# A change to a kernel

A Trainium2 kernel in raw Bass. Each change is traced through the code before it is run; then its result is given, and at the end why.

## The inputs

From the reference program:

~~~python
D_MODEL = 2048
BATCH = 1
SEQ = 512
DEPTH = 1
N_MIXERS = 3
GRID_W = 64
BRANCH_W = D_MODEL
NORM_EPS = 1e-6
POOL_WINDOWS = (2, 4, 8, 16)
N_POOL_GROUPS = 4
POOL_GROUP_DIM = BRANCH_W // N_POOL_GROUPS
GLA_HEADS = 4
GLA_KEY_W = D_MODEL // 2
GLA_VAL_W = BRANCH_W
GLA_DK = GLA_KEY_W // GLA_HEADS
GLA_DV = GLA_VAL_W // GLA_HEADS
GLA_LOWRANK = 16
GLA_TAU = 16.0
GLA_CHUNK = 64
ATTN_HEAD_DIM = 128
ATTN_HEADS = BRANCH_W // ATTN_HEAD_DIM
ATTN_KV_HEADS = 4
ATTN_GROUP = ATTN_HEADS // ATTN_KV_HEADS
ATTN_Q_W = ATTN_HEADS * ATTN_HEAD_DIM
ATTN_KV_W = ATTN_KV_HEADS * ATTN_HEAD_DIM
ATTN_BLOCK = 128
ROPE_AXIS_DIM = ATTN_HEAD_DIM // 2
ROPE_THETA = 10000.0
HEAD_DIM = 64
A_Q_HEADS = 12
A_KV_HEADS = 4
A_GROUP = A_Q_HEADS // A_KV_HEADS
WINDOW = 128
BLOCK = 128
B_HEADS = 12
C_HEADS = 4
C_HEAD_DIM = 128
MEM_TOKENS = 256
N_BRANCHES = 3
A_WIDTH = A_Q_HEADS * HEAD_DIM
A_KV_WIDTH = A_KV_HEADS * HEAD_DIM
B_WIDTH = B_HEADS * HEAD_DIM
C_WIDTH = C_HEADS * C_HEAD_DIM
def setup_inputs(seed=0):
    out = dict(first_inputs(seed))
    for name, value in second_inputs(seed + 1).items():
        if name != "x":
            out[name + "_2"] = value
    return out
def setup_inputs(seed=0):
    import zlib
    import numpy as np
    out = dict(_drawn_inputs(seed))
    spreads = {}
    factors = {'b_mod': 4.053,
     'pool_scale': 2.941,
     'norm_gain_2': 8.0,
     'mem_norm_gain_2': 8.0,
     'q_gain_a_2': 8.0,
     'k_gain_a_2': 8.0,
     'sinks_a_2': 200.0,
     'q_gain_b_2': 8.0,
     'k_gain_b_2': 8.0,
     'q_gain_c_2': 8.0,
     'k_gain_c_2': 8.0}
    for name, (base, spread) in spreads.items():
        noise = np.random.default_rng([zlib.crc32(name.encode()), seed]).standard_normal(out[name].shape)
        drawn = base * np.exp(spread * noise) if base else spread * noise
        out[name] = __import__('jax').numpy.asarray(drawn.astype(out[name].dtype))
    for name, factor in factors.items():
        out[name] = (out[name] * factor).astype(out[name].dtype)
    return out
~~~

## The kernel

This version passes the check below. Parts that the changes do not touch are left out, as marked.

~~~python
from contextlib import ExitStack, contextmanager
import numpy as np
import concourse.bass as bass
from concourse import mybir
F32 = mybir.dt.float32
F32R = mybir.dt.float32r
ACT = mybir.ActivationFunctionType
ALU = mybir.AluOpType
P = 128
D = 2048
T = 512
KT = D // P
# ... lines 13 to 16 left out
ROW = T + 2 * PAD
HEAD = 64
GROUPS = 3
HEADS_A, HEADS_B, HEADS_C = 12, 12, 4
EPS = 1e-6
# ... lines 22 to 71 left out
class At:
# ... lines 73 to 86 left out
    def value(self):
        return self.c if self.i is None else self.i.register * self.k + self.c
    def lowest(self):
        return self.c if self.i is None else self.i.first * self.k + self.c
    def positive(self):
        assert self.i is None or self.lowest() > 0
        return self.lowest() > 0
    def pick(self, size=1):
        return slice(self.c, self.c + size) if self.i is None else bass.ds(self.value(), size)
ONE = 1
def program(nc, stream, wmod, cvec, xT, memT, cols_in, const_in, dist_in, x_store, c_store, mkv_store, sig_store, silu_store, out):
    ctx = ExitStack()
    with ctx:
        def sem(name):
            return ctx.enter_context(nc.semaphore(name))
        KB = 1024
# ... lines 103 to 118 left out
        pw_lo = [sb(f"pw_lo{n}", [P, 8 * P], F32R, at_w + at * KB) for n, at in enumerate((4, 16, 20))]
        x1 = sb("x1", [P, 2, KT, T], F32R, at_x1)
        x2 = sb("x2", [P, 2, KT, T], F32R, at_x2)
        x1_hi, x1_lo = x1[:, 0, :, :], x1[:, 1, :, :]
        x2_hi, x2_lo = x2[:, 0, :, :], x2[:, 1, :, :]
        x3 = sb("x3", [P, KT, T], F32, at_x3)
        s1_0, a11, a12, s3, a22, s2_s4, s1_1, s1_2 = [
            sb(f"factor_{name}", [P, 8 * P], F32, at_x3 + 4 * KB * n) for n, name in
            enumerate(("s1_0", "a11", "a12", "s3", "a22", "s2_s4", "s1_1", "s1_2"))]
        s1 = [s1_0, s1_1, s1_2]
        cat = [at_const]
        def keep(name, shape, dt, size):
            at = cat[0]
            cat[0] += (size + 31) // 32 * 32
            assert cat[0] <= at_scratch
            return sb(name, shape, dt, at)
        ident = keep("ident", [P, P], F32, 512)
        ones = keep("ones", [P, P], F32, 512)
        blocks = keep("blocks", [P, P], F32, 512)
        edges = keep("edges", [P, 4, 2 * PAD], F32, 256)
        slopes = keep("slopes", [P, HEADS_A], F32, 48)
        causal = keep("causal", [P, P], F32, 512)
        cols = keep("cols", [P, NCOLS], F32, 4 * NCOLS)
        mod = keep("mod", [P, 3 * KT], F32, 4 * 3 * KT)
        hn_g = keep("hn_g", [P, KT], F32, 4 * KT)
        g_sq = keep("g_sq", [P, KT], F32, 4 * KT)
        mod_part = keep("mod_part", [P, 4], F32, 16)
        neg_max = keep("neg_max", [P, 8], F32, 32)
        den = keep("den", [P, 8], F32, 32)
        rden = keep("rden", [P, 8], F32, 32)
        sink_exp = keep("sink_exp", [P, 8], F32, 32)
# ... lines 150 to 155 stand in the diff
                return cols[:, a:b]
            return cols[:, (n + a).pick()] if isinstance(n, At) else cols[:, a + n:a + n + 1]
        tmp = sb("tmp", [P, 2, T], F32, at_scratch)
        var = sb("var", [P, T], F32, at_scratch + 4 * KB)
        rs = sb("rs", [P, T], F32, at_scratch + 6 * KB)
        rs_sq = sb("rs_sq", [P, T], F32, at_scratch + 8 * KB)
        urow = sb("urow", [P, ROW], F32, at_scratch + 4 * KB)
        wsum = [sb(f"wsum{n}", [P, ROW], F32, at_scratch + 4 * KB + (n + 1) * 4 * ROW) for n in range(2)]
        at_upper = at_scratch + 4 * KB + 3 * 4 * ROW
        r_x = sb("r_x", [P, T], F32, at_upper)
        sig0 = sb("sig0", [P, T], F32, at_upper)
        turn = [sb("turn0", [P, T], F32, at_scratch + 2 * KB), sb("turn1", [P, T], F32, at_upper)]
        c_rows = sb("c_rows", [P, D], F32, at_upper + 2 * KB)
        sq_a = sb("sq_a", [P, T], F32, at_upper)
        sq_b = sb("sq_b", [P, T], F32, at_scratch + 4 * KB)
        sum_a = sb("sum_a", [P, T], F32, at_scratch + 6 * KB)
        sum_b = sb("sum_b", [P, T], F32, at_scratch + 8 * KB)
        r_one = sb("r_one", [P, T], F32, at_upper + 8 * KB)
        r_both = sb("r_both", [P, T], F32, at_upper + 6 * KB)
        x_in = sb("x_in", [P, 2, T], F32, at_scratch)
        gate_sig = sb("gate_sig", [P, 3, T], F32, at_upper)
        sig_back = [gate_sig, sb("sig_back1", [P, 3, T], F32, at_scratch)]
        part = [sb("part0", [P, T], F32, at_upper + 6 * KB), sb("part1", [P, T], F32, at_scratch + 8 * KB)]
        first_term = sb("first_term", [P, T], F32, at_upper)
        second_sum = sb("second_sum", [P, T], F32, at_scratch)
        fifth_term = sb("fifth_term", [P, T], F32, at_scratch + 8 * KB)
        logits = [sb(f"logits{n}", [P, T], F32, at_upper + 2 * KB * (n + 1)) for n in range(2)]
        x_prime = sb("x_prime", [P, T], F32, at_scratch + 6 * KB)
        x_back = sb("x_back", [P, 2, T], F32, at_upper + 2 * KB)
        result = sb("result", [P, 2, T], F32, at_scratch + 2 * KB)
        at_mod = [at_x2, at_x2 + 8 * KB, at_x2 + 16 * KB, at_x2 + 24 * KB, at_x2 + 48 * KB, at_x2 + 56 * KB,
# ... lines 187 to 218 left out
        bank = [ctx.enter_context(nc.psum_tensor(f"bank{n}", [P, T], F32)) for n in range(8)]
# ... lines 220 to 223 left out
        misc = bank[7]
# ... lines 225 to 237 left out
        var_ready, rs_ready = sem("var_ready"), sem("rs_ready")
# ... lines 239 to 247 left out
        msrc_ready, misc_full, misc_free = sem("msrc_ready"), sem("misc_full"), sem("misc_free")
# ... lines 249 to 285 left out
        from_one = [*acc_free, ctx_free, misc_free, misc_full, pv_done, *result_stored,
# ... lines 287 to 298 left out
        def split_hi(act, t):
            s = t + 3
            act.drain()
            if s.i is None and s.c >= TOTAL:
# ... lines 303 to 312 left out
        def split_lo(dve, t):
            s = t + 3
            dve.drain()
            if s.i is None and s.c >= TOTAL:
# ... lines 317 to 319 left out
            nc.vector.tensor_tensor(w_lo[:, q, :], raw_quarter(s), w_hi[:, q, :].bitcast(F32),
                                    ALU.subtract).then_inc(lo_ready, 1)
        def tile_products(bank_ap, q, k, x_hi, x_lo, kx, start, stop, tokens=T):
            hi, lo = w_hi[:, q, k * P:(k + 1) * P], w_lo[:, q, k * P:(k + 1) * P]
            nc.tensor.matmul(bank_ap[:, :tokens], hi, x_hi[:, kx, :], start=start, stop=False)
            nc.tensor.matmul(bank_ap[:, :tokens], hi, x_lo[:, kx, :], start=False, stop=False)
            return nc.tensor.matmul(bank_ap[:, :tokens], lo, x_hi[:, kx, :], start=False, stop=stop)
        def panel(pe, g, r, x_hi, x_lo, between=None, tokens=T, ready=None):
            pe.wait_ge(acc_free[r.parity()], (r.half() + ONE).value())
            for q in range(4):
                if between and q in between:
                    between[q]()
                if ready is not None:
                    pe.wait_ge(ready, 4 * (q + 1))
                t = g.times(4) + q
                pe.wait_ge(lo_ready, (t + 1).value())
                for k in range(4):
                    mm = tile_products(acc[r.parity()], q, k, x_hi, x_lo, 4 * q + k, q == 0 and k == 0,
                                       q == 3 and k == 3, tokens)
                mm.then_inc(w_used, 1)
        class Factor:
            def __init__(self, l, i=None):
                self.n = At(l, 21, i)
                self.pair = At(l // 7, 3, i)
                self.o, self.j, self.slot = l % 7, l // 7 % 3, l % 3
            def ahead(self, count):
                l = self.n.c + count
                if self.n.i is None and (l >= PRODUCTS + 7 * OUT_PAIRS or self.n.c < PRODUCTS <= l):
                    return None
                return Factor(l, self.n.i)
        def block_in_stream(pair, row, column):
            return stream[(pair.times(2) + (PANELS + row)).pick(), :, column * 8 * P:(column + 1) * 8 * P].rearrange(
                "a p n -> p (a n)")
        def rstd_guess(act, width, m):
            act.wait_ge(var_ready, (m + 1).value())
            nc.scalar.activation(rs[:, :width], var[:, :width], ACT.Ln)
            act.drain()
# ... lines 357 to 362 stand in the diff
            dve.drain()
            nc.vector.scalar_tensor_tensor(dst, rs_sq[:, :width], 1.5, rs[:, :width], ALU.add, ALU.mult)
            dve.drain()
        def tile(x, n):
            return x[:, n.pick(), :].rearrange("p a t -> p (a t)")
        LEN = {"b": [P * (n + 1) for n in range(NB)], "a": [P] + [2 * P] * (NB - 1), "c": [MEM] * NB}
        KEY0 = {"b": [0] * NB, "a": [0] + [P * n for n in range(NB - 1)], "c": [0] * NB}
        OFF = {kind: [sum(LEN[kind][:n]) for n in range(NB)] for kind in LEN}
        def rows_of(kind, slot):
            return slice(0, P) if kind == "c" else slice(HEAD * slot, HEAD * slot + HEAD)
        class Attention:
            def __init__(self, kind, job, keys):
                self.kind, self.job, self.keys = kind, job, keys
                self.heads = 1 if kind == "c" else 2
                self.head = At(job.c + 12, job.k, job.i) if kind == "c" else job.times(2)
                self.done = self.head + self.heads
                self.pairs = 2 * self.heads
                self.base = self.head.times(4)
                self.tile = job + {"a": -6, "b": 6, "c": 0}[kind]
        def block_of(kind, k):
            if kind == "c":
                return 0, k
            return k % 2, NB - 1 - k // 2
        def attend_bank(k):
            return attend[k % 4]
        READS, COPIES = 2, 4
        def together(at, beat, first):
            return [p for p in range(at.pairs) if first + p // 2 * 2 == beat] if at else []
        YZ = [9, 10, *range(9), *range(11, KT)]
        class Window:
            def __init__(self, g, r, first, prev=None, prev_n=None, misc_n=None, rs_n=None, out_n=None,
# ... lines 394 to 398 left out
                self.norms = norms if norms is not None else [] if first == "gate" else [first]
                self.panels = panels
            def norm_at(self, beat, panel_beat):
                n = (beat - panel_beat) // 4
                if (beat - panel_beat) % 4 or not 0 <= n < len(self.norms):
                    return None
                return self.norms[n], self.r + n, self.rs_n + n, None if self.misc_n is None else self.misc_n + ((self.prev == "v") + n)
        def pe_scores(pe, at, p):
# ... lines 407 to 412 left out
            for k in (2 * p, 2 * p + 1):
                slot, n = block_of(at.kind, k)
                rows, width, k0 = rows_of(at.kind, slot), LEN[at.kind][n], KEY0[at.kind][n]
# ... lines 416 to 419 left out
                nc.tensor.matmul(attend_bank(k)[:, :width], q_t[rows, n * P:(n + 1) * P],
                                 k_t[rows, k0:k0 + width], start=True, stop=True).then_inc(score_full, 1)
# ... lines 422 to 433 left out
        def pe_values(pe, at):
            pe.wait_ge(ctx_free, (at.job + ONE).value())
# ... lines 436 to 452 left out
        def pe_squares(pe, source, weights, width, m):
            pe.wait_ge(msrc_ready, (m + 1).value())
            pe.wait_ge(misc_free, (m + ONE).value())
            nc.tensor.matmul(misc[:, :width], weights[:, :], source[:, :width], start=True, stop=True).then_inc(misc_full, 1)
        def pe_split_squares(pe, weights, m):
            pe.wait_ge(msrc_ready, (m + 1).value())
            pe.wait_ge(misc_free, (m + ONE).value())
            nc.tensor.matmul(misc[:, :], weights[:, :], square_hi[:, :], start=True, stop=False)
            nc.tensor.matmul(misc[:, :], weights[:, :], square_lo[:, :], start=False, stop=True).then_inc(misc_full, 1)
        def pe_turn_values(pe, source, width, m):
            pe.wait_ge(msrc_ready, (m + 1).value())
            pe.wait_ge(misc_free, (m + ONE).value())
            for kb in range(width // P):
                mm = nc.tensor.transpose(misc[:, kb * P:(kb + 1) * P], source[:, kb * P:(kb + 1) * P], ident[:, :])
            mm.then_inc(misc_full, 1)
        def pe_window(pe, w):
            at = w.attention
            def before(beat):
# ... lines 471 to 478 left out
                norm = w.norm_at(beat, 6)
                if norm:
                    pe_split_squares(pe, ones_r if norm[0] == "qc" else blocks_r, norm[3])
# ... lines 482 to 487 left out
        def act_exp(act, at, p):
            for k in (2 * p, 2 * p + 1):
# ... lines 490 to 492 left out
                nc.scalar.activation(seg, seg, ACT.Exp, bias=neg_max[:, k:k + 1], scale=-1.0,
                                     accum_out=den[:, k:k + 1]).then_inc(exp_done, 1)
                if at.kind == "a":
                    nc.scalar.activation(sink_exp[:, k:k + 1], neg_max[:, k:k + 1], ACT.Exp,
                                         bias=sink_col[:, slot:slot + 1]).then_inc(sink_done, 1)
        def act_turned(act, at, p):
            if p == 0:
                act.wait_ge(pv_done, (at.head + ONE).value())
            for k in (2 * p, 2 * p + 1):
                slot, n = block_of(at.kind, k)
                act.wait_ge(turned_full, (at.base + (k + 1)).value())
                o, width = OFF[at.kind][n], LEN[at.kind][n]
                nc.scalar.activation(probs_t[:, slot, o:o + width], attend_bank(k)[:, :width], ACT.Copy).then_inc(turned_copied, 1)
        def act_window(act, w):
            at = w.attention
            for s in range(4 * w.panels):
                t = w.t + s
                split_hi(act, t)
                if s == 0 and w.prev == "z":
                    act.wait_ge(z_made, (w.prev_n + 1).value())
                    nc.scalar.activation(z_exp[:, :], z_t[:, :], ACT.Exp, scale=-1.0).then_inc(z_exp_ready, 1)
                if s == 0 and w.extra:
                    w.extra()
                for p in together(at, s, 1):
                    act_exp(act, at, p)
                norm = w.norm_at(s, 4)
                if norm:
                    act.wait_ge(plain_ready, (norm[2] - 7).value())
                    act.wait_ge(misc_full, (norm[3] + ONE).value())
                    nc.scalar.activation(square_hi[:, :], plain[:, :], ACT.Square).then_inc(square_hi_ready, 1)
                if s == 4 and w.first == "gate":
                    act_gate(act, 0, w.out_n)
                if s in (1, 2) and w.first == "gate":
                    nc.scalar.activation(x2_hi[:, YZ[s - 1], :], x3[:, YZ[s - 1], :], ACT.Copy).then_inc(yz_hi, 1)
                for p in together(at, s, 5):
# ... lines 528 to 534 stand in the diff
        def dve_gate(dve, r, t, b):
            dve.wait_ge(w_used, t.value())
            nc.vector.tensor_tensor(gate_sig[:, b, :], acc[r.parity()][:, :], r_both[:, :], ALU.mult).then_inc(gate_made, 1)
            dve.drain().then_inc(acc_free[r.parity()], 1)
        def dve_mask(dve, at, p):
            n = block_of("b", 2 * p)[1]
            for slot in range(2):
                if p == 0:
                    dve.wait_ge(job_loaded[slot], (at.job + 1).times(32 - 16 * slot).value())
                seg = neg_c[:, slot, n * P:(n + 1) * P]
                nc.vector.tensor_tensor(seg, seg, causal[:, :], ALU.add)
        def dve_scores(dve, at, p):
            dve.drain()
            for k in (2 * p, 2 * p + 1):
                slot, n = block_of(at.kind, k)
                width = LEN[at.kind][n]
                dve.wait_ge(score_full, (at.base + (k + 1)).value())
                if at.kind == "a":
                    bias, most = bias_a[:, slot, 2 * P - width:], neg_sink[:, slot:slot + 1]
                else:
                    bias, most = (neg_c[:, slot, :width] if at.kind == "b" else zero_c[:, :]), 3e38
                nc.vector.memset(arrived[:, k:k + 1], 0.0)
                nc.vector.tensor_tensor_reduce(
                    out=probs[:, slot, OFF[at.kind][n]:OFF[at.kind][n] + width], in0=attend_bank(k)[:, :width], in1=bias,
                    scale=-1.0, scalar=most, op0=ALU.add, op1=ALU.min, accum_out=neg_max[:, k:k + 1]).then_inc(score_read, 1)
        def dve_denominator(dve, at, p):
            dve.wait_ge(exp_done, (at.base + (2 * p + 2)).value())
            seg = slice(2 * p, 2 * p + 2)
            if at.kind == "a":
                dve.wait_ge(sink_done, (at.base + (2 * p + 2 - 48)).value())
                nc.vector.tensor_tensor(den[:, seg], den[:, seg], sink_exp[:, seg], ALU.add)
# ... lines 566 to 572 left out
        def norms_end(dve):
            rstd_newton(dve, rs[:, :], T, At(7))
            nc.vector.tensor_tensor(r_both[:, :], rs[:, :], r_one[:, :], ALU.mult)
            dve.drain()
        def forget_sum(dve, step):
# ... lines 578 to 580 left out
            ins = nc.vector.tensor_tensor(b[:HEADS_B, n:], a[:HEADS_B, n:], a[:HEADS_B, :T - n], ALU.add)
# ... lines 582 to 584 left out
        def dve_context(dve, at):
            dve.drain()
            dve.wait_ge(pv_done, (at.done + ONE).value())
# ... lines 588 to 593 left out
        def dve_window(dve, w):
            at = w.attention
            before = acc[(w.r - 1).parity()]
            for s in range(4 * w.panels):
# ... lines 598 to 604 left out
                if s == 0 and w.before is not None:
# ... lines 606 to 608 left out
                if s == 0 and w.prev == "v":
                    dve.wait_ge(w_used, t.value())
                    dve.wait_ge(misc_full, (w.misc_n + ONE).value())
# ... lines 612 to 623 left out
                norm = w.norm_at(s, 4)
                if norm:
                    dve.wait_ge(w_used, t.value())
                    nc.vector.tensor_tensor(plain[:, :], acc[norm[1].parity()][:, :], r_both[:, :], ALU.mult).then_inc(plain_ready, 1)
                    dve.drain().then_inc(acc_free[norm[1].parity()], 1)
                    nc.vector.tensor_tensor(msrc[:, :], plain[:, :], plain[:, :], ALU.mult)
                    dve.drain()
                    dve.wait_ge(square_hi_ready, (norm[2] - 7).value())
                    nc.vector.tensor_tensor(square_lo[:, :], msrc[:, :], square_hi[:, :].bitcast(F32),
                                            ALU.subtract).then_inc(msrc_ready, 1)
                if s == 4 and w.first == "gate":
                    dve_gate(dve, w.r, t, 0)
                if s in (4, 5) and w.first == "gate":
                    yz_low(dve, s - 4)
                if at and 2 <= s < 2 + at.pairs:
                    dve_denominator(dve, at, s - 2)
                if at and at.kind == "b":
                    for p in together(at, s, 0)[:1]:
                        if s > 0:
                            dve.drain()
                        dve_mask(dve, at, p)
                if s == 3 and w.prev == "v":
                    dve.wait_ge(misc_full, (w.misc_n + 1 + ONE).value())
                    nc.vector.tensor_copy(v_n[:, :, :].rearrange("p b d -> p (b d)"), misc[:, :]).then_inc(v_ready, 1)
                    dve.drain().then_inc(misc_free, 1)
                if s == 2 and w.prev == "z":
                    dve.wait_ge(z_exp_ready, (w.prev_n + 1).value())
                    nc.vector.tensor_scalar(z_exp[:, :], z_exp[:, :], 1.0, None, ALU.add)
                    dve.drain()
                if s == 5 and w.biased is not None:
                    for slot in range(2):
                        n = (w.biased - 6).times(2) + slot
                        nc.vector.tensor_scalar(bias_a[:, slot, :], dist_a[:, :], slopes[:, n.pick()], None, ALU.mult)
                        nc.vector.tensor_copy(sink_col[:, slot:slot + 1], col("sinks", n))
                    dve.drain()
# ... lines 659 to 670 stand in the diff
                if norm:
                    rstd_newton(dve, rs[:, :], T, norm[2])
                    dst, ready, gain = {"kb": (k_t, k_ready, "kg_b"), "ka": (k_t, k_ready, "kg_a"),
                                        "qb": (q_t, q_ready, "qg_b"), "qa": (q_t, q_ready, "qg_a"),
                                        "qc": (q_t, q_ready, "qg_c")}[norm[0]]
                    nc.vector.scalar_tensor_tensor(dst[:, :], plain[:, :], col(gain), rs[:, :],
                                                   ALU.mult, ALU.mult).then_inc(ready, 1)
                if s == 7 and w.prev == "z":
                    dve.drain()
                    nc.vector.tensor_tensor(z_t[:, :], z_t[:, :], z_exp[:, :], ALU.mult)
            if w.first == "gate":
                dve_context(dve, at)
        def forget_rows(pool, n):
            pool.wait_ge(score_read, (n.times(8) + 1 + ONE).value())
            for slot in range(2):
                row = n.times(2) + slot
                pool.dma_start(neg_c[:, slot, :], c_store[row.pick(), :].to_broadcast([P, T])).then_inc(job_loaded[slot], 16)
        def silu_z(pool, n):
            if n.positive():
                pool.wait_ge(ctx_free, (n + ONE).value())
            else:
                pool.wait_ge(sig_stored[0], 16 * (2 + PAIRS))
                pool.wait_ge(sig_stored[1], 16 * (1 + PAIRS))
            pool.dma_start(z_t[:, :], sig_store[KT + n.parity(), n.half().pick(), :, :].rearrange(
                "a p t -> p (a t)")).then_inc(job_loaded[0], 16)
        def pool_window(pool, w):
            if w.loads is None:
                return
            kind, n = w.loads
            if kind == "b":
                forget_rows(pool, n)
                silu_z(pool, n)
            else:
                pool.wait_ge(pv_done, (n + 24 + ONE).value())
# ... lines 705 to 707 left out
        def windows(eng, run, extra=None):
            gb, rb, ga, ra, gc, rc = (FIRST["b"], RESULT["b"], FIRST["a"], RESULT["a"], FIRST["c"], RESULT["c"])
            def b_job(j, attention):
                run(eng, Window(At(gb + 3 * j.c, 3 * j.k, j.i), At(rb + 3 * j.c, 3 * j.k, j.i),
                                "kb", "v" if attention else None, None, j.times(3) + (7 if attention else 8), j.times(2) + 8,
                                attention=attention, extra=extra if attention is None else None,
# ... lines 714 to 737 left out
            run(eng, Window(At(gc), At(rc), "qc", "z", At(11 - HEADS_B // 2), At(36), At(28), attention=last,
                            before=Attention("a", At(10), At(8)), loads=("c", At(0))))
            for i in range(1, HEADS_C + 1):
                before, last = last, Attention("c", At(11 + i), At(i))
                if i < HEADS_C:
                    run(eng, Window(At(gc + 2 * i), At(rc + 2 * i), "qc", "z", At(11 + i - HEADS_B // 2), At(36 + i), At(28 + i),
# ... lines 744 to 750 left out
        def _(sp):
# ... lines 752 to 758 left out
            def mod_rows(m):
                k = (KT + m if m < KT else m - KT if m < 2 * KT else m) * P
                if MOD_BEFORE[m] is not None:
# ... lines 762 to 809 left out
            def load_factors(pair, which):
                first = pair.i is None and pair.c in (0, PAIRS)
                tiles = KT // 2 if pair.c == PAIRS else 0
                if "a11" in which:
                    if first:
                        sp.wait_ge(t_ready, tiles + 2)
                    else:
                        sp.wait_ge(pw_lo_ready, ((pair - 1).times(7) + 1).value())
                        if pair.i is None:
# ... lines 819 to 838 left out
            def load_s1(pair, j, tile=None):
                if tile is not None:
# ... lines 841 to 904 left out
        def _(pe):
# ... lines 906 to 933 left out
            for j in range(4):
                pe.wait_ge(hs_ready, 4 * (j + 1))
                for o in range(FRONT):
                    if j == 0 and o < 2:
                        pe.wait_ge(acc_free[o], HEADS_C + ONE)
                    if j == 0 and o == 1:
                        mem_later(2 * HEADS_C)
                    if j == 0 and o == 7:
                        pe.wait_ge(misc_free, 2 * HEADS_C + ONE)
# ... lines 943 to 949 left out
            def group(grp, g, r):
                pe.wait_ge(pooled_ready, 4 * grp + 4)
                for q in range(4):
                    n = At(r + q)
                    pe.wait_ge(acc_free[n.parity()], (n.half() + ONE).value())
# ... lines 955 to 960 left out
            for j in range(4):
                pe.wait_ge(h_ready, 4 * (j + 1))
                for o in range(FRONT):
                    if j == 0 and o < 2:
                        pe.wait_ge(acc_free[o], RESULT["gate_a"] // 2 + ONE)
# ... lines 966 to 1017 left out
            pe.wait_ge(score_read, 1 + ONE)
# ... lines 1019 to 1028 left out
            def branches(g, r, ready=None):
                tiles = HEADS_A * HEAD // P, HEADS_B * HEAD // P, HEADS_C
                ends = [sum(tiles[:n + 1]) for n in range(3)]
                for q in range(4):
                    if ready is not None:
                        pe.wait_ge(ready, max(YZ.index(k) for k in range(4 * q, 4 * q + 4)) + 1)
                    pe.wait_ge(lo_ready, (g.times(4) + (q + 1)).value())
                    for k in range(4):
# ... lines 1037 to 1039 left out
                        if first:
                            pe.wait_ge(acc_free[(r + b).parity()], ((r + b).half() + ONE).value())
# ... lines 1042 to 1059 left out
        def _(act):
# ... lines 1061 to 1066 left out
            def memory_squares(p):
                act.wait_ge(mem_loaded[p], 16)
                nc.scalar.activation(mem_squares[:, p, :], mem_raw[:, 4 * p:4 * p + 4, :].rearrange("p k t -> p (k t)"),
                                     ACT.Square).then_inc(mem_square_ready, 1)
            def memory_hi(k):
                nc.scalar.activation(memn_hi[:, k, :], mem_raw[:, k, :], ACT.Copy, scale=col("mem_g", k)).then_inc(memn_hi_ready, 1)
# ... lines 1073 to 1084 left out
            def mem_key_squares(n):
                act.wait_ge(mem_plain_ready, n)
                act.wait_ge(misc_full, n - 1 + ONE)
                nc.scalar.activation(msrc0[:, :], mem_plain[:, (n - 1) % 2, :], ACT.Square).then_inc(msrc_ready, 1)
            def mem_values(n):
                act.wait_ge(misc_full, n + ONE)
                act.wait_ge(mem_out_stored[(n - 1) % 2], 16 * ((n - 1) // 2))
                nc.scalar.activation(mem_out[:, (n - 1) % 2, :], misc[:, :MEM], ACT.Copy).then_inc(mem_v_ready, 1)
                act.drain().then_inc(misc_free, 1)
            def square_of_x(p):
# ... lines 1095 to 1097 left out
                nc.scalar.activation(x_squares[:, p % 4, :],
                                     x3[:, 2 * p:2 * p + 2, :].rearrange("p k t -> p (k t)"),
                                     ACT.Square).then_inc(x_square_ready, 1)
            def scaled_hi(k):
                act.wait_ge(xr_ready, k + 1)
                act.wait_ge(scale_ready, k // 4 + 1)
                nc.scalar.activation(x1_hi[:, k, :], x3[:, k, :], ACT.Copy, scale=mod[:, KT + k:KT + k + 1]).then_inc(hs_hi, 1)
            for n in range(2 * HEADS_C):
                for s in range(4):
# ... lines 1107 to 1111 left out
                    if mem_kind(n) == "k" and s == 3:
                        rstd_guess(act, MEM, At(n))
# ... lines 1114 to 1117 left out
                    if n == 0 and s == 3:
                        rstd_guess(act, MEM, At(0))
                    if n == 5 and s == 3:
                        rstd_guess(act, T, At(5))
# ... lines 1122 to 1154 left out
            def h_high(k):
                act.wait_ge(turn_made, k + 1)
                act.wait_ge(shift_ready, k // 4 + 1)
                nc.scalar.activation(x1_hi[:, k, :], turn[k % 2][:, :], ACT.Identity, bias=mod[:, k:k + 1]).then_inc(h_hi, 1)
            def group_out(n):
                g, r = (FIRST["group_a"], RESULT["group_a"]) if n < 8 else (FIRST["group_b"] - 2, RESULT["group_b"] - 8)
                act.wait_ge(w_used, 4 * g + n + 1)
                nc.scalar.activation(x3[:, n, :], acc[(r + n) % 2][:, :], ACT.Copy, scale=col("pool_scale", n)).then_inc(group_ready, 1)
                act.drain().then_inc(acc_free[(r + n) % 2], 1)
            def gate_sigmoid(n):
                act.wait_ge(w_used, 4 * FIRST["gate_a"] + 3 * FRONT + n + 1 if n < FRONT else 4 * (FIRST["gate_b"] + n - FRONT + 1))
                act.wait_ge(sig_used, n + ONE)
# ... lines 1167 to 1224 left out
            def normed_hi(m):
                act.wait_ge(x1_ready, m + 1)
                nc.scalar.activation(x1_hi[:, m, :], x3[:, m, :], ACT.Copy, scale=hn_g[:, m:m + 1]).then_inc(hn_hi, 1)
            def squares_of_x1(m):
                if m > 1:
                    act.wait_ge(sq_added, m - 1)
                nc.scalar.activation((sq_a, sq_b)[m % 2][:, :], x3[:, m, :], ACT.Square).then_inc(sq_ready, 1)
            def first_block(k):
                act.wait_ge(hn_ready, 2 * k + 1)
                act.wait_ge(x1_stored[k], 32)
                nc.scalar.activation(x3[:, 2 * k, :HALF], x3[:, 2 * k, :HALF], ACT.Copy,
                                     scale=hn_g[:, 2 * k:2 * k + 1]).then_inc(b11_made, 1)
            def two_tiles(x, k):
                return x[:, 2 * k:2 * k + 2, :].rearrange("p a t -> p (a t)")
            def token_sums_hi(k):
# ... lines 1240 to 1243 left out
                nc.scalar.activation(two_tiles(x2_hi, k), two_tiles(x3, k), ACT.Copy, scale=-1.0).then_inc(t_hi, 1)
            def factor_hi(f):
                if f is None:
# ... lines 1247 to 1267 left out
            def sigmoid_of(m, slot, sign=1.0):
                z_row = m.i is None and m.c > 2 * GATE_PAIRS + 2
                act.wait_ge(logits_made, (m + 1).value())
                nc.scalar.activation(logits[slot][:, :], logits[slot][:, :], ACT.Silu if z_row else ACT.Sigmoid,
                                     scale=sign).then_inc(sig_made, 1)
# ... lines 1273 to 1281 left out
            def act_product(l, i=None):
                f = Factor(l, i)
                if f.o == 0 and f.pair.positive() and not (i is None and l == PRODUCTS):
# ... lines 1285 to 1320 left out
            for s in range(16):
# ... lines 1322 to 1328 left out
                if s == 3:
                    rstd_guess(act, T, At(6))
                if s == 4:
                    rstd_guess(act, T, At(7))
# ... lines 1333 to 1339 left out
                if s == 8:
                    act.wait_ge(f_abs, 1)
                    nc.scalar.activation(f_c[:, :], f_b[:, :], ACT.Exp, scale=-1.0)
                    act.drain()
                    nc.scalar.activation(f_c[:, :], f_c[:, :], ACT.Ln, bias=1.0).then_inc(f_ln, 1)
# ... lines 1345 to 1375 left out
            def gated_beat(n, b):
                t = (n.times(4) + (g + b)).times(4)
                for s in range(4):
# ... lines 1379 to 1381 left out
                    if n.i is None and n.c == 0 and b == 2:
                        if s == 0:
                            act.wait_ge(ctx_free, HEADS_A // 2 + HEADS_B // 2 + HEADS_C + ONE)
# ... lines 1385 to 1394 left out
                    if s == 2:
                        y_high(n - 1)
            branch_beat(At(1))
            with steps(act, 0, KT // 2 - 1) as i:
                for n in range(2):
                    branch_beat(At(2 + n, 2, i))
            y_high(At(KT - 1))
            def store_result(n):
                act.wait_ge(result_ready, n + 1)
                act.dma_start(out[n * P:(n + 1) * P, :], result[:, n % 2, :]).then_inc(result_stored[n % 2], 16)
            g = FIRST["out"]
            for s in range(8):
                split_hi(act, At(4 * g + s))
                token_sums_hi(KT // 2 + s)
                if s == 6:
                    act.wait_ge(lo_ready, 4 * PANELS)
                    factor_hi(Factor(PRODUCTS))
                if s == 7:
                    act.wait_ge(w_used, 4 * PANELS - 2)
                    factor_hi(Factor(PRODUCTS + 1))
                    store_result(0)
            act.wait_ge(w_used, 4 * PANELS)
            for l in range(PRODUCTS, PRODUCTS + 7 * OUT_PAIRS):
                act_product(l)
            store_result(KT - 2)
            store_result(KT - 1)
            for n in range(2):
                act.wait_ge(result_stored[n], 16 * KT // 2 + ONE)
        @block.vector
        def _(dve):
# ... lines 1425 to 1430 stand in the diff
                nc.vector.tensor_scalar(col(name), col(name), width ** -0.5, None, ALU.mult)
            dve.drain()
            def variance(source, width, features):
                nc.vector.tensor_scalar(var[:, :width], source, 1.0 / features, EPS, ALU.mult, ALU.add).then_inc(var_ready, 1)
            def mod_column(m):
                slot = MOD_SLOT[m]
                dve.wait_ge(wmod_loaded[slot], 16 * (MOD_NTH[m] + 1))
                nc.vector.memset(arrived[:, slot % 8:slot % 8 + 1], 0.0)
                nc.vector.tensor_tensor_reduce(out=wmod_sb[slot][:, :], in0=wmod_sb[slot][:, :], in1=c_rows[:, :], scale=1.0,
                                               scalar=0.0, op0=ALU.mult, op1=ALU.add,
                                               accum_out=mod_part[:, m % 4:m % 4 + 1]).then_inc(wmod_used, 1)
            def mod_biases(m, count, plus):
                dve.drain()
                at = [KT, 0, 2 * KT][m // KT] + m % KT
                a, b = COLS["b_mod"]
                return nc.vector.scalar_tensor_tensor(mod[:, at:at + count], mod_part[:, m % 4:m % 4 + count], plus,
                                                      cols[:, a + at:a + at + count], ALU.add, ALU.add)
            def memory_high(k):
                nc.vector.tensor_scalar(memn_hi[:, k, :], mem_raw[:, k, :], col("mem_g", k), None, ALU.mult)
            def memory_low(k):
                if k < 8:
                    dve.wait_ge(mem_square_ready, k // 4 + 1)
                else:
                    dve.wait_ge(memn_hi_ready, k - 7)
                nc.vector.scalar_tensor_tensor(memn_lo[:, k, :], mem_raw[:, k, :], col("mem_g", k),
                                               memn_hi[:, k, :].bitcast(F32), ALU.mult, ALU.subtract).then_inc(memn_ready, 1)
            for p in range(2):
                dve.wait_ge(mem_loaded[p], 16)
                for k in range(4 * p, 4 * p + 4):
                    memory_high(k)
# ... lines 1461 to 1469 left out
            def mem_result(n):
                dve.wait_ge(w_used, 4 * n)
                dve.wait_ge(misc_full, max(n - 2, 0) + ONE)
# ... lines 1473 to 1477 left out
            def mem_variance(n):
                dve.wait_ge(misc_full, n + ONE)
                variance(misc[:, :MEM], MEM, P)
                dve.drain().then_inc(misc_free, 1)
            def mem_keys(n):
                rstd_newton(dve, rs[:, :MEM], MEM, At(n))
                if n > 2:
                    dve.wait_ge(mem_out_stored[(n - 1) % 2], 16 * ((n - 1) // 2))
                nc.vector.scalar_tensor_tensor(mem_out[:, (n - 1) % 2, :], mem_plain[:, (n - 1) % 2, :], col("kg_c"),
                                               rs[:, :MEM], ALU.mult, ALU.mult).then_inc(mem_k_ready, 1)
            def add_square_of_x(p):
                dve.wait_ge(x_square_ready, p + 1)
                nc.vector.tensor_tensor(x_squares[:, p % 4 - 1, :], x_squares[:, p % 4 - 1, :], x_squares[:, p % 4, :],
                                        ALU.add).then_inc(x_square_added, 1)
# ... lines 1492 to 1552 left out
            def window_sums(n):
# ... lines 1554 to 1556 left out
                for j in range(level):
                    width = ROW - (1 << (j + 1)) + 1
                    nc.vector.tensor_tensor(wsum[j % 2][:, :width], source[:, :width],
                                            source[:, 1 << j:(1 << j) + width], ALU.add)
# ... lines 1561 to 1579 left out
            def turned(k):
                dve.wait_ge(w_used, 4 * (FIRST["group_a"] - 1) + k // 4 + 1)
                nc.vector.tensor_tensor(turn[k % 2][:, :], x1_hi[:, k, :].bitcast(F32), x1_lo[:, k, :].bitcast(F32),
                                        ALU.add).then_inc(turn_made, 1)
            def h_low(k):
                dve.wait_ge(h_hi, k + 1)
                nc.vector.scalar_tensor_tensor(x1_lo[:, k, :], turn[k % 2][:, :], mod[:, k:k + 1],
                                               x1_hi[:, k, :].bitcast(F32), ALU.add, ALU.subtract).then_inc(h_ready, 1)
# ... lines 1588 to 1659 left out
            def residual(m):
# ... lines 1661 to 1663 left out
                nc.vector.scalar_tensor_tensor(x3[:, m, :], acc[r % 2][:, :], mod[:, 2 * KT + m:2 * KT + m + 1],
                                               x_in[:, m % 2, :], ALU.mult, ALU.add).then_inc(x1_ready, 1)
# ... lines 1666 to 1670 left out
            def sums(m):
# ... lines 1672 to 1677 left out
                else:
                    nc.vector.tensor_tensor(sum_a[:, :], sum_a[:, :], square[:, :], ALU.add)
                    nc.vector.scalar_tensor_tensor(sum_b[:, :], square[:, :], g_sq[:, m:m + 1], sum_b[:, :],
                                                   ALU.mult, ALU.add).then_inc(sq_added, 1)
# ... lines 1682 to 1702 left out
            def factor_lo(f):
                dve.drain()
                if f is None:
# ... lines 1706 to 1710 left out
            def weight_sum(f):
                if f is None:
                    return
                once = (f.pair + 1).times(16).value()
                if f.o == 2:
                    dve.wait_ge(a11_loaded, once)
                    dve.wait_ge(s1_summed, once)
                    nc.vector.tensor_tensor(s2_s4[:, :], s1[f.j][:, :], a11[:, :], ALU.add).then_inc(w_sum_made, 1)
                else:
                    dve.wait_ge(a12_loaded, once)
                    nc.vector.tensor_tensor(s2_s4[:, :], s2_s4[:, :], a12[:, :], ALU.add).then_inc(w_sum_made, 1)
            def added(f, term, copies, source):
                dve.wait_ge(term_copied, (f.pair.times(4) + copies).value())
                nc.vector.tensor_tensor(term[:, :], term[:, :], source[:, :], ALU.add).then_inc(row_read, 1)
            def row_of(f, slot):
                return result[:, slot, :] if f.n.i is None and f.n.c >= PRODUCTS else logits[slot]
            def row_free(f, slot):
                if f.n.i is None and f.n.c >= PRODUCTS:
                    dve.wait_ge(result_stored[slot], 16 * (f.pair.c - PAIRS + 1) + ONE)
                else:
                    dve.wait_ge(sig_stored[slot], (f.pair + (2 - slot)).times(16).value())
            def folded(f, slot, half, term):
                row_free(f, slot)
                nc.vector.tensor_tensor(row_of(f, slot)[:, half], term[:, :HALF], term[:, HALF:], ALU.add)
            def chain_folded(pair, j, into):
                dve.wait_ge(term_copied, pair.times(4).value())
                nc.vector.tensor_tensor(into[:, :HALF], into[:, :HALF], chain[j][:, HALF:], ALU.add).then_inc(row_read, 1)
            def times_r(slot):
                nc.vector.tensor_tensor(logits[slot][:, :], logits[slot][:, :], r_both[:, :], ALU.mult).then_inc(logits_made, 1)
            def with_x(n, half=None):
                half = slice(0, T) if half is None else half
                dve.wait_ge(x_back_loaded[n % 2], 16 * (n // 2 + 1))
                return nc.vector.tensor_tensor(result[:, n % 2, half], x_back[:, n % 2, half], result[:, n % 2, half],
                                               ALU.subtract if n % 2 else ALU.add)
# ... lines 1745 to 1819 left out
            for s in range(16):
# ... lines 1821 to 1829 left out
                if s == 3:
# ... lines 1831 to 1833 left out
                    nc.vector.scalar_tensor_tensor(var[:, :], score[1][:, :], 1.0 / D, r_one[:, :], ALU.mult, ALU.mult)
                    dve.drain().then_inc(score_read, 1)
                    nc.vector.tensor_tensor(var[:, :], var[:, :], r_one[:, :], ALU.mult)
                    dve.drain()
                    nc.vector.tensor_scalar(var[:, :], var[:, :], EPS, None, ALU.add).then_inc(var_ready, 1)
# ... lines 1839 to 1847 left out
                if s == 6:
                    dve.drain()
                    nc.vector.tensor_scalar(f_a[:, :], f_a[:, :], col("b_forget"), None, ALU.add)
# ... lines 1851 to 1885 left out
            def branch(n, b, slot, loaded):
                if loaded is None:
# ... lines 1888 to 1897 left out
                if b == 1:
                    nc.vector.tensor_tensor(part[0][:, :], part[0][:, :], part[1][:, :], ALU.add)
                    dve.drain()
                if b == 2:
                    nc.vector.tensor_tensor(tile(x3, n), part[0][:, :], part[1][:, :], ALU.add).then_inc(y_ready, 1)
# ... lines 1903 to 1933 left out
            def branch_beat(n, slot, loaded, before, k=None):
                for s in range(4):
# ... lines 1936 to 1938 left out
                    if s == 1 and k is not None:
# ... lines 1940 to 1953 left out
            def finish(n):
# ... lines 1955 to 1959 left out
                nc.vector.tensor_tensor(result[:, n, :], acc[r % 2][:, :], back, ALU.add).then_inc(result_ready, 1)
# ... lines 1961 to 1982 left out
        def _(pool):
# ... lines 1984 to 2019 left out
            def sum_s1(pair):
# ... lines 2021 to 2023 left out
                pool.dma_start(s1[pair.c % 3][:, :], block_in_stream(pair, 1, 1), accum_op=ALU.add).then_inc(s1_summed, 16)
            def sum_s3(pair):
                pool.wait_ge(s3_loaded, (pair + 1).times(16).value())
                pool.dma_start(s3[:, :], block_in_stream(pair, 0, 0), accum_op=ALU.add).then_inc(s3_summed, 16)
# ... lines 2028 to 2078 left out
def weight_stream(inputs):
    w_in = inputs["w_in_2"][0]
    sizes = [HEADS_A * HEAD, HEADS_A * HEAD // GROUPS, HEADS_A * HEAD // GROUPS, HEADS_A * HEAD] + \
        [HEADS_B * HEAD] * 4 + [HEADS_B, HEADS_C * P, HEADS_C * P, 3 * D]
    qa, ka, va, za, qb, kb, vb, zb, fb, qc, zc, gates = np.split(w_in, np.cumsum(sizes)[:-1], axis=1)
    order = np.concatenate([np.arange(HEAD * h, HEAD * h + HEAD) for h in a_heads()])
    qa, za = panels(qa[:, order]), panels(za[:, order])
    ka, va = panels(ka), panels(va)
    qb, kb, vb, zb, qc, zc = (panels(w) for w in (qb, kb, vb, zb, qc, zc))
# ... lines 2088 to 2113 left out
    return np.ascontiguousarray(np.concatenate(
        [mem, by_rows(u[:FRONT]), u[FRONT:], *grouped[:2], by_rows(g[:FRONT]), *grouped[2:], g[KT // 2:], pool_out, panels(forget), *(g[1:2] for g in gates),
         mixed(kb, qb, vb), *a, mixed(qc, zc), *(g[:1] for g in gates), branch, w_out[:2], *pairs]))
# ... lines 2117 to 2129 left out
def shape_constants():
# ... lines 2131 to 2136 left out
    full = np.concatenate(
        [np.eye(P), np.ones((P, P)), (p[:, None] // HEAD == p[None, :] // HEAD).astype(float),
# ... lines 2139 to 2167 left out
~~~

## The check

Each version is built for the chip and then run in the instruction-level simulator with its race detector on. The run must end, and the outputs must be finite and agree with the reference within bounds. A version can fail by a data race, a semaphore race, a deadlock, NaN or inf, wrong values, a read of memory that it has not written, or a refusal by the build. The simulator fills memory that was never written with NaN and refuses most reads of bytes that still belong to an earlier tile. The race detector takes semaphore waits and drains, with what follows from them, as order. Queue order serves between TensorE's matmuls and transposes, except in the row-tile case below; on another engine it does not order a compute instruction's write after an earlier compute instruction's read, whatever the distance. It also counts as data races, when nothing orders them, two engines on one PSUM bank and 32-partition quadrant, reads included; two matmuls from different row tiles of one tiling mode into one bank and quadrant; and two Pool instructions in which different Q7 cores both read or both write the same 16 partitions, the cores being counted from each operand's start partition. A wait on an engine's compute instruction covers its earlier compute instructions. Most reads of SBUF or PSUM bytes last written under another tensor's name are refused, padding included.

## Change 1, to the kernel above

~~~diff
--- before.py
+++ after.py
@@ -150,6 +150,7 @@
         sink_col = keep("sink_col", [P, 2], F32, 8)
         neg_sink = keep("neg_sink", [P, 2], F32, 8)
         arrived = keep("arrived", [P, 8], F32, 32)
+        eps = keep("eps", [P, 1], F32, 4)
         def col(name, n=None):
             a, b = COLS[name]
             if n is None:
@@ -357,6 +358,14 @@
             nc.scalar.activation(rs[:, :width], rs[:, :width], ACT.Exp, scale=-0.5)
             act.drain()
             nc.scalar.activation(rs_sq[:, :width], rs[:, :width], ACT.Square).then_inc(rs_ready, 1)
+        def norm_guess(act, features, m):
+            act.wait_ge(misc_full, (m + 1 + ONE).value())
+            nc.scalar.activation(rs[:, :], misc[:, :], ACT.Ln, scale=1.0 / features, bias=eps[:, :])
+            nc.scalar.activation(var[:, :], misc[:, :], ACT.Identity, scale=1.0 / features, bias=eps[:, :])
+            act.drain().then_inc(misc_free, 1)
+            nc.scalar.activation(rs[:, :], rs[:, :], ACT.Exp, scale=-0.5)
+            act.drain()
+            nc.scalar.activation(rs_sq[:, :], rs[:, :], ACT.Square).then_inc(rs_ready, 1)
         def rstd_newton(dve, dst, width, m):
             dve.wait_ge(rs_ready, (m + 1).value())
             nc.vector.scalar_tensor_tensor(rs_sq[:, :width], rs_sq[:, :width], -0.5, var[:, :width], ALU.mult, ALU.mult)
@@ -528,7 +537,7 @@
                     act_turned(act, at, p)
                 norm = w.norm_at(s, 6)
                 if norm:
-                    rstd_guess(act, T, norm[2])
+                    norm_guess(act, P if norm[0] == "qc" else HEAD, norm[3])
         def act_gate(act, b, n):
             act.wait_ge(gate_made, (n.times(3) + (b + 1)).value())
             nc.scalar.activation(gate_sig[:, b, :], gate_sig[:, b, :], ACT.Sigmoid).then_inc(gsig_ready, 1)
@@ -659,12 +668,6 @@
                     nc.vector.tensor_scalar(neg_sink[:, :], sink_col[:, :], -1.0, None, ALU.mult)
                 if s == 5 and w.prev == "z":
                     nc.vector.reciprocal(z_exp[:, :T // 2], z_exp[:, :T // 2])
-                norm = w.norm_at(s, 6)
-                if norm:
-                    dve.wait_ge(misc_full, (norm[3] + 1 + ONE).value())
-                    nc.vector.tensor_scalar(var[:, :], misc[:, :], 1.0 / (P if norm[0] == "qc" else HEAD), EPS,
-                                            ALU.mult, ALU.add).then_inc(var_ready, 1)
-                    dve.drain().then_inc(misc_free, 1)
                 if s == 6 and w.prev == "z":
                     nc.vector.reciprocal(z_exp[:, T // 2:], z_exp[:, T // 2:])
                 norm = w.norm_at(s, 7)
@@ -1425,6 +1428,7 @@
             for one in from_one:
                 dve.drain().then_inc(one, 1)
             dve.wait_ge(cols_loaded, 16)
+            nc.vector.memset(eps[:, :], EPS)
             nc.vector.tensor_tensor(hn_g[:, :], col("final_g"), col("norm_g"), ALU.mult)
             nc.vector.tensor_tensor(g_sq[:, :], col("final_g"), col("final_g"), ALU.mult)
             for name, width in (("qg_a", HEAD), ("qg_b", HEAD), ("qg_c", P)):
~~~

### Trace

1. The hunks, in order.
- Hunk 1 adds the constant tile `eps`, [P, 1] fp32, through `keep`; `cat[0]` grows by 32 bytes.
- Hunk 2 adds `norm_guess` on ScalarE: waits on `misc_full`, reads `misc` (bank 7) and `eps`, writes `rs`, `var`, `rs_sq`, increments `misc_free` and `rs_ready`.
- Hunk 3 makes `act_window` call `norm_guess(act, ..., norm[3])` at beat `norm_at(s, 6)` in place of `rstd_guess(act, T, norm[2])`.
- Hunk 4 removes the VectorE block at `norm_at(s, 6)`: its wait on `misc_full`, its read of `misc`, its write of `var`, its increments of `var_ready` and `misc_free`.
- Hunk 5 adds `nc.vector.memset(eps[:, :], EPS)` at the start of the vector program.

2. Space for `eps`. `keep` asserts `cat[0] <= at_scratch`. The values of `at_const`, `at_scratch` and `NCOLS` are left out, so the total cannot be formed.

3. Who writes `eps` before ScalarE reads it? The memset precedes `dve.drain()` after the `qg_a`, `qg_b`, `qg_c` scaling. In each norm ScalarE waits on `plain_ready` at beat 4, which a later VectorE instruction increments. The drain and that wait order the memset before the first bias read. The memset covers all four bytes on 128 partitions under the name `eps`.

4. Operand legality. The Trainium skill, ScalarE: Activation LUTs, states that an ACTIVATE computes func(scale·in + bias) with an immediate or a per-partition pointer for each. ScalarE may read PSUM. `Ln` of `misc/64 + 1e-6` equals the old `Ln` of `var`, and `Identity` gives `var` itself. `features` is 128 for "qc" and 64 otherwise, as in the removed line. The values agree up to one rounding.

5. Counts for the first windows. `b_job` without attention has `misc_n` 8, `rs_n` 8, no "v": `norm[2]` = 8, `norm[3]` = 8. `pe_split_squares` waits `msrc_ready` ≥ 9 and `misc_free` ≥ 9; its last matmul raises `misc_full` to 10. `norm_guess` waits `misc_full` ≥ 8 + 1 + 1 = 10, the same value as the removed wait. With a second norm four beats later: `norm[3]` = 9, wait 11, and TensorE needs `misc_free` ≥ 10, now given by the `act.drain()` of the first. For j = 1 with attention: `misc_n` = 10, turn of values is use 10, norms are uses 11 and 12, `rs_n` = 10. For the first "qc" window: use 36, wait 38, `rs_n` 28. Last printed form: `At(36 + i)`, `At(28 + i)`. Each use still yields exactly one `misc_free` and each norm one `rs_ready`.

6. `var_ready` loses its window increments and its window waits together. The remaining users are `rstd_guess` with indices 0 to 7. The windows start at `rs_n` 8, so these come earlier in the count and are unaffected. `rs_ready` continues at 9 from `norm_guess`, matching `rstd_newton(dve, rs, T, norm[2])` waiting 9.

7. Can an increment of `misc_free` meet a wait ambiguously? It now comes from VectorE (values copy, beat 3) and ScalarE (norms). Use m + 1 on TensorE waits for the free of use m, and the free of use m + 1 follows `misc_full` of use m + 1. The increments form one chain. The beat-4 wait `misc_full` ≥ `norm[3] + ONE` is unchanged.

8. Bank 7 collisions. TensorE writes use m, increments on the last matmul; ScalarE reads twice, drains, then frees. VectorE's copy of `misc` for use 10 ended before its drain raised `misc_free`, which TensorE awaited before use 11. Only one engine holds the bank at a time.

9. Is ScalarE's write of `rs` and `var` ordered after VectorE's reads for the previous norm? Previously `var_ready` carried that order. Previous norm at beat 7: `rstd_newton` reads `rs_sq`, `var`, `rs`, with drains, then `scalar_tensor_tensor(dst, plain, col(gain), rs)` reads `rs`. Next norm at beat 8 on VectorE: write `plain`, `dve.drain()`, `msrc`, `dve.drain()`, then `square_lo` with `then_inc(msrc_ready, 1)`. TensorE waits `msrc_ready` ≥ m + 1, increments `misc_full`, ScalarE waits m + 2. The chain covers all beat-7 reads. Across windows the same holds, since each norm's beat 4 follows earlier VectorE work in its queue, and a wait on an instruction covers the earlier ones.

10. What VectorE work lay between `msrc_ready` at beat 4 and the old `var_ready` at beat 6 and is no longer covered? Printed: `dve_denominator`, the `bias_a`, `sink_col`, `neg_sink` writes, the first reciprocal of `z_exp`. The question is whether any touches `var` (scratch + 4 KB), `rs` (+6 KB) or `rs_sq` (+8 KB). `rs` and `rs_sq` are live from beat 6 to 7 and `var` was written at beat 6. `gate_sig` lies at `at_upper`, above +10 KB since 3·4·ROW ≥ 6 KB. `part[1]`, `sig_back1`, `sum_a`, `x_prime` belong to other phases. The addresses of `z_exp`, `bias_a`, `plain`, `msrc` are left out.

11. Did later ScalarE reads rely on `var_ready` for VectorE writes of beat 5? `bias_a`, `sink_col`, `neg_sink` are written at s == 5. ScalarE reads `sink_col` in `act_exp` of the next window, after the left-out lines 490 to 492; `neg_max` there comes from `dve_scores`, which is later in VectorE's queue and begins with `dve.drain()`. The opposite direction, ScalarE's read of `sink_col` before the beat-5 overwrite, is untouched by the diff.

12. The removed `dve.drain()` at beat 6. Neighbours: reciprocal of `z_exp[:, :256]` at beat 5, of `z_exp[:, 256:]` at beat 6, disjoint halves. Beat 7 has `dve.drain()` before `z_t * z_exp`, and `rstd_newton` drains twice. `neg_sink` written at beat 5 is read after the drain in `dve_scores`. `dve_mask` at s > 0 drains first. `split_lo` starts with a drain, so beats are separated as well.

13. The removed VectorE wait on `misc_full` ≥ m + 2. VectorE still learns it one beat later: `rs_ready` follows ScalarE's wait on that value. The next writes of `square_lo` and `msrc` come after `rstd_newton`. Only the reciprocal at beat 6 and the work of left-out lines 598 to 623 at beat 7 lose this order.

14. Same-engine order in `norm_guess`. `Ln` and `Identity` write different tiles; the drain precedes `Exp` on `rs`; the second drain precedes `Square`. `var` is complete before `rs_ready`.

15. Deadlock? ScalarE at beat 6 waits on TensorE's split squares, as it did indirectly through VectorE. TensorE's next use waits on ScalarE's drain. No new cycle appears.

16. Weighing. No printed line shows a fault. The riskiest new access is ScalarE's write of `rs` and `var`, closed by `square_lo ... then_inc(msrc_ready, 1)` through TensorE to `act.wait_ge(misc_full, ...)`. The space assert and unseen aliases remain open. The version is expected to pass.

Verdict before the run: it passes the check (chance of passing: 80 in 100).

### Result

The version passed the check. It also gave the right result on a Trainium2 chip.

## Why change 1 passed

A near version failed with a data race:

~~~text
PsumBankConflict: PSUM bank conflict (core 0): DVE READ(bank7) and the earlier Activation READ(bank7) both use PSUM bank 7, partitions 0-31, and nothing orders them: the earlier instruction is Activation instruction #821 and engine DVE is only synchronized with Activation instructions through #820.
Prior Instruction I-11175 : ACT Activation wait:S[var_ready]>=8 out=[dt.float32@rs_90_set:[[512, 128], [1, 512]]] in=[dt.float32@bank7_set:[[512, 128], [1, 512]], dt.float32@eps_87_set:[[1, 128], [1, 1]], 0.015625, 0] func=ActivationFunctionType.Ln 
[cut]
~~~

From that version to this one:

~~~diff
--- before.py
+++ after.py
@@ -352,17 +352,19 @@
             return stream[(pair.times(2) + (PANELS + row)).pick(), :, column * 8 * P:(column + 1) * 8 * P].rearrange(
                 "a p n -> p (a n)")
-        def rstd_guess(act, width, m, straight=None):
-            if straight is not None:
-                done, features = straight
-                act.wait_ge(misc_full, (done + 1 + ONE).value())
-                act.wait_ge(var_ready, m.value())
-                nc.scalar.activation(rs[:, :width], misc[:, :width], ACT.Ln, scale=1.0 / features, bias=eps[:, :])
-            else:
-                act.wait_ge(var_ready, (m + 1).value())
-                nc.scalar.activation(rs[:, :width], var[:, :width], ACT.Ln)
+        def rstd_guess(act, width, m):
+            act.wait_ge(var_ready, (m + 1).value())
+            nc.scalar.activation(rs[:, :width], var[:, :width], ACT.Ln)
             act.drain()
             nc.scalar.activation(rs[:, :width], rs[:, :width], ACT.Exp, scale=-0.5)
             act.drain()
             nc.scalar.activation(rs_sq[:, :width], rs[:, :width], ACT.Square).then_inc(rs_ready, 1)
+        def norm_guess(act, features, m):
+            act.wait_ge(misc_full, (m + 1 + ONE).value())
+            nc.scalar.activation(rs[:, :], misc[:, :], ACT.Ln, scale=1.0 / features, bias=eps[:, :])
+            nc.scalar.activation(var[:, :], misc[:, :], ACT.Identity, scale=1.0 / features, bias=eps[:, :])
+            act.drain().then_inc(misc_free, 1)
+            nc.scalar.activation(rs[:, :], rs[:, :], ACT.Exp, scale=-0.5)
+            act.drain()
+            nc.scalar.activation(rs_sq[:, :], rs[:, :], ACT.Square).then_inc(rs_ready, 1)
         def rstd_newton(dve, dst, width, m):
             dve.wait_ge(rs_ready, (m + 1).value())
@@ -536,5 +538,5 @@
                 norm = w.norm_at(s, 6)
                 if norm:
-                    rstd_guess(act, T, norm[2], (norm[3], P if norm[0] == "qc" else HEAD))
+                    norm_guess(act, P if norm[0] == "qc" else HEAD, norm[3])
         def act_gate(act, b, n):
             act.wait_ge(gate_made, (n.times(3) + (b + 1)).value())
@@ -667,10 +669,4 @@
                 if s == 5 and w.prev == "z":
                     nc.vector.reciprocal(z_exp[:, :T // 2], z_exp[:, :T // 2])
-                norm = w.norm_at(s, 6)
-                if norm:
-                    dve.wait_ge(misc_full, (norm[3] + 1 + ONE).value())
-                    nc.vector.tensor_scalar(var[:, :], misc[:, :], 1.0 / (P if norm[0] == "qc" else HEAD), EPS,
-                                            ALU.mult, ALU.add).then_inc(var_ready, 1)
-                    dve.drain().then_inc(misc_free, 1)
                 if s == 6 and w.prev == "z":
                     nc.vector.reciprocal(z_exp[:, T // 2:], z_exp[:, T // 2:])
~~~

The weak place is `misc`, PSUM bank 7, once ScalarE reads it directly. The deciding rule comes from the check and from the Trainium skill, PSUM — Partial Sum Buffer: two engines may not use one bank and 32-partition quadrant unordered, reads against reads included. The message agrees.

The near version let ScalarE run `Ln` on `misc` after `misc_full` reached `done + 1 + ONE`, and kept VectorE's `tensor_scalar(var, misc, ...)`, which waits for the same value. Its extra `act.wait_ge(var_ready, m.value())` asks for 8 at the first norm, the count left by earlier norms; this norm's VectorE read would make it 9. The message shows that: I-11175, `wait:S[var_ready]>=8`, `Ln` from bank 7 with scale 0.015625 = 1/64. The VectorE instruction is cut, so the `var` line is the likely partner.

This version removes the VectorE read. ScalarE makes both `rs` and `var` from `misc`, then `act.drain().then_inc(misc_free, 1)` lets TensorE reuse the bank only after both reads. VectorE gets `var` through `rs_ready`. Its remaining window read of `misc`, the `v_n` copy, ends in `dve.drain().then_inc(misc_free, 1)` before the next use. In the original kernel ScalarE's guess read only `var`, so no second reader existed. This version was also run on a chip, and gave the right result.

The trace in hindsight. The forecast was right. Step 8 decided it: with the VectorE block gone, ScalarE alone reads a norm's use of bank 7 and drains before `misc_free`. Step 9 closed the lost `var_ready` order through `msrc_ready` and `misc_full`. 

The counts hold: waits 10, 11 and 38 on `misc_full`, 9 on `rs_ready`. Step 5 assumed a second norm in `b_job`, whose `norms` argument is left out. Steps 2, 10, 11 and 13 rested on left-out lines; step 12 relied on `split_lo` being called every beat, in left-out lines. The pass settles the space assert, and settles for the checker the unseen aliases and the dropped drain.

To carry over. When a read of a PSUM bank moves to another engine, list every engine that still reads that bank on the same semaphore value, since two reads also conflict. Then check that the bank's free signal follows the completion of the last read, here through a drain.
